# A change to a kernel

A Trainium2 kernel in raw Bass. Each change is traced through the code before it is run; then its result is given, and at the end why.

## The inputs

From the reference program:

~~~python
D_MODEL = 1024
BATCH = 1
SEQ = 256
DEPTH = 2
N_MIXERS = 2
N_A_LAYERS = (DEPTH + 1) // 2
N_B_LAYERS = DEPTH // 2
EPS = 1e-6
D_FF = ((8 * D_MODEL // 3 + 127) // 128) * 128
A_DK = 128
A_DV = 128
A_HEADS = D_MODEL // A_DK
A_CONV = 4
A_CHUNK = 64
B_HD = 64
B_HEADS = D_MODEL // B_HD
B_KV_HEADS = 4
B_WINDOW = 128
B_BLOCK = 128
DEPTH_2 = 1
HEAD_DIM = 64
ATTN_Q_HEADS = D_MODEL // (2 * HEAD_DIM)
ATTN_KV_HEADS = ATTN_Q_HEADS // 4
ATTN_GROUP = ATTN_Q_HEADS // ATTN_KV_HEADS
ATTN_WIDTH = ATTN_Q_HEADS * HEAD_DIM
KV_WIDTH = ATTN_KV_HEADS * HEAD_DIM
WINDOW = 128
BLOCK = 128
ROPE_THETA = 500000.0
ROT_DIM = HEAD_DIM // 4
RWKV_HEADS = D_MODEL // (2 * HEAD_DIM)
RWKV_WIDTH = RWKV_HEADS * HEAD_DIM
DECAY_RANK = 64
ICLR_RANK = 64
GATE_RANK = 128
N_BRANCH = 2
D_FF_2 = 4 * D_MODEL
PLE_DIM = 256
NORM_EPS = 1e-6
GN_EPS = 64e-5
O_Q = 0
O_K = O_Q + ATTN_WIDTH
O_V = O_K + KV_WIDTH
O_RWKV = O_V + KV_WIDTH
O_GATE = O_RWKV + RWKV_COLS
_drawn_inputs = setup_inputs
def setup_inputs(seed=0):
    out = dict(first_inputs(seed))
    for name, value in second_inputs(seed + 1).items():
        if name != "x":
            out[name + "_2"] = value
    return out
def setup_inputs(seed=0):
    import zlib
    import numpy as np
    out = dict(_drawn_inputs(seed))
    spreads = {}
    factors = {'ffn1_norm': 3.741,
     'ffn2_norm': 4.946,
     'a_out_norm': 4.998,
     'b_sinks': 8.577,
     'q_norm_2': 8.0,
     'k_norm_2': 8.0,
     'sink_2': 8.0,
     'w2_2': 4.435,
     'k_k_2': 4.038,
     'k_a_2': 3.266,
     'lnx_w_2': 3.857,
     'lnx_b_2': 8.0,
     'norm_ple_2': 26.328,
     'b_b_in': 6.519,
     'b_b_out': 6.877}
    for name, (base, spread) in spreads.items():
        noise = np.random.default_rng([zlib.crc32(name.encode()), seed]).standard_normal(out[name].shape)
        drawn = base * np.exp(spread * noise) if base else spread * noise
        out[name] = __import__('jax').numpy.asarray(drawn.astype(out[name].dtype))
    for name, factor in factors.items():
        out[name] = (out[name] * factor).astype(out[name].dtype)
    return out
~~~

## The kernel

This version passes the check below. Parts that the changes do not touch are left out, as marked.

~~~python
import numpy as np
import concourse.bass as bass
from concourse import mybir
F32 = mybir.dt.float32
F32R = mybir.dt.float32r
U32 = mybir.dt.uint32
ALU = mybir.AluOpType
ACT = mybir.ActivationFunctionType
AX = mybir.AxisListType
P = 128
T = 256
NB = T // P
D = 1024
KD = D // P
# ... lines 15 to 73 left out
    for lv in range(LEVELS - 1):
# ... lines 75 to 83 left out
ROWS_A = {}
ROWS_B = {}
def _rows():
# ... lines 87 to 94 left out
    for name, n in (("a_w_conv", 96), ("w0_2", 8), ("a0_2", 8), ("r_k_2", 8), ("a_out_norm", 1),
# ... lines 96 to 100 left out
JOBS = [("gu0", "narrow", 11), ("down0", "wide", 11), ("a_in", "narrow", 8), ("a_out", "wide", 4),
        ("gu1", "narrow", 11), ("down1", "wide", 11), ("gu2", "narrow", 11), ("down2", "wide", 11),
        ("b_in", "narrow", 3), ("b_out", "wide", 4), ("gu3", "narrow", 11), ("down3", "wide", 11),
        ("in2", "narrow", 9), ("up_attn", "wide", 2), ("up_rwkv", "wide", 2), ("out2", "wide", 4),
        ("ff1", "narrow", 8), ("ff2", "wide", 16), ("ple", "wide", 1), ("ple_gate", "wide", 4)]
PIECE_OF, FILL_OF, COUNT_OF = {}, {}, {}
_p = _f = 0
for _name, _kind, _n in JOBS:
    PIECE_OF[_name], FILL_OF[_name], COUNT_OF[_name] = _p, _f, _n
    _p += 2 * _n if _kind == "narrow" else _n
    _f += _n if _kind == "narrow" else 2
# ... lines 112 to 149 left out
def build(nc, A, out, stop=None):
# ... lines 151 to 166 left out
    sq = fixed.take("sq", [P, KD, T])
# ... lines 168 to 192 left out
    def column(name, i=0):
        if name == "both":
            return small[:, 48 + i:49 + i]
        if name in ROWS_A:
            return cols[:, ROWS_A[name][0] + i:ROWS_A[name][0] + i + 1]
        return cols[:, P + ROWS_B[name][0] + i:P + ROWS_B[name][0] + i + 1]
# ... lines 199 to 203 left out
    D_ps = nc.alloc_psum_tensor("dense_ps", [P, 4, 512], F32)
    M_ps = nc.alloc_psum_tensor("mixer_ps", [P, 4, 512], F32)
# ... lines 206 to 237 left out
    others = {"a_in": "a_w_in", "a_out": "a_w_out", "b_in": "b_w_in", "b_out": "b_w_out", "in2": "w_in_2",
# ... lines 239 to 244 left out
    jobs_of = {"ffn0": ["gu0", "down0"], "mixer_a": ["a_in", "a_out"], "ffn1": ["gu1", "down1"],
# ... lines 246 to 250 left out
    pieces_of = {n: 2 * c if k == "narrow" else c for n, k, c in JOBS}
# ... lines 252 to 258 left out
    BEFORE = {"mixer_a": "down0", "ffn1": "a_out", "ffn2": "down1", "mixer_b": "down2", "ffn3": "b_out",
# ... lines 260 to 267 left out
    FOLDED = [n for s in STAGES if s in LATE_SCALE for n in ([6, 7] if s == "hybrid" else [NORM[s]])]
# ... lines 269 to 274 left out
    wide_jobs = [n for n, k, _ in JOBS if k == "wide"]
# ... lines 276 to 288 left out
    HG = HEADS_A // GROUPS_A
    m = Map(nc, arena, end)
    qkv = m.take("qkv", [P, 24, T])
    z_gate = m.take("z_gate", [P, 8, T])
# ... lines 293 to 298 left out
    PARTS = ((("v_tok", 8), ("neg_lt", 8)), (("att_t", 8), ("q_dec", HG), ("k_dec", HG)), (("inv", 8), ("inv_t", 8)))
    def group_set(maps, g):
        return {n: m_.take(f"{n}{g}", [P, c, P]) for m_, part in zip(maps, PARTS) for n, c in part}
    assert (PIECE_OF["a_out"] + 3) % SLOTS == 0
    SET_A = (group_set((m, m, m), 0),
             group_set([Map(nc, at_, at_ + PIECE * 4) for at_ in (base, raw_at, arena - PIECE * 4)], 1))
    at = m.at
    o_hi = m.take("o_hi", [P, 8, T], F32R)
    o_lo = m.take("o_lo", [P, 8, T], F32R)
    after_o, m.at = m.at, at
    dec_t = m.take("dec_t", [P, 8, P])
# ... lines 310 to 314 left out
    state = m.take("state_a", [P, HG, P])
    rest = m.take("rest_a", [P, HG, P])
    sq_h = Map(nc, h_at, arena).take("sq_h", [P, 8, T])
    SQ_A = (sq, sq_h)
# ... lines 319 to 325 left out
    def banks(first, n, tensor=None):
        t = M_ps if tensor is None else tensor
        return t[:, first:first + n, :].rearrange("p b (s i) -> p (b s) i", i=P)
# ... lines 329 to 331 left out
    a_graw, a_sq, a_ss, a_ln, a_rs, a_norm = (sem(f"a_{n}") for n in ("graw", "sq", "ss", "ln", "rs", "norm"))
    a_gupto, a_grow, a_dsub, a_dexp, a_erow, a_turn, a_vtok, a_kdec, a_qdec = (
        sem(f"a_{n}") for n in ("gupto", "grow", "dsub", "dexp", "erow", "turn", "vtok", "kdec", "qdec"))
    a_kk, a_kq, a_att, a_lt, a_init, a_silu = (sem(f"a_{n}") for n in ("kk", "kq", "att", "lt", "init", "silu"))
    a_v0, a_vn0, a_s, a_state, a_ks, a_rest, a_v1, a_vn1, a_o, a_osq, a_oss, a_oln, a_ors, a_osplit = (
        sem(f"a_{n}") for n in ("v0", "vn0", "s", "state", "ks", "rest", "v1", "vn1", "o", "osq", "oss", "oln", "ors",
# ... lines 338 to 345 left out
    def quads(pe, bank, half, lhs, rhs):
        for s4 in range(4):
            for q in range(2):
                p_ = slice(64 * q, 64 * q + 64)
# ... lines 350 to 352 left out
    def inverse_pe(pe, nt_of, x, xt, y, ready, batch, last, beside=lambda lv: None):
        low, up = slice(64, P), slice(0, 64)
        for lv in range(LEVELS):
# ... lines 356 to 388 left out
    def inverse_act(act, y, batch, beside=lambda lv: None):
        beside(0)
        for lv in range(1, LEVELS):
            for half in range(2):
                act.wait_ge(y_mm, 14 * batch + 2 * lv + half + 1)
                act.activation(y[:, 4 * half:4 * half + 4, :], banks(half, 1), ACT.Copy).then_inc(y_kept, 1)
            beside(lv)
    def inverse_dve(dve, nt_of, x, xt, batch, last, beside=lambda lv: None):
        for lv in range(LEVELS):
            for half in range(2):
# ... lines 399 to 403 left out
                for i, (out_, name) in enumerate(((x, "merge"), (xt, "merge_t"))):
                    to = out_[:, 4 * half:4 * half + 4, :]
                    if lv == LEVELS - 1:
# ... lines 407 to 409 left out
                        rows_, cols_ = ((slice(64, P), slice(0, 64)), (slice(0, 64), slice(64, P)))[i]
                        data = banks(half, 1, D_ps) if i else banks(half, 1)
                        end_ = dve.tensor_copy(to[rows_, a:b, cols_], data[rows_, a:b, cols_])
                        continue
                    if lv == 0:
                        data = nt_of(half) if i else banks(half, 1)
                    else:
                        data = banks(half, 1, D_ps) if i else banks(half, 1)
                    end_ = dve.copy_predicated(out=blocks(to, lv, i), mask=merge_mask(name, lv),
# ... lines 419 to 425 left out
    def mixer_a_pe(pe, run_narrow, wide):
# ... lines 427 to 443 left out
        def square_sums(g, which, to):
            for k in range(2):
                last = pe.matmul(to[:, k, :], ones,
# ... lines 447 to 456 left out
        def values_turned(g, to):
            for h in range(HG):
                for b in range(NB):
                    last = pe.transpose(to[:, 2 * h + b, :], qkv[:, qkv_tile(2, g, h), P * b:P * b + P], ident)
            last.then_inc(a_turn, 1)
        def keys_turned(g, to):
            for h in range(HG):
                last = pe.transpose(to[:, h, :], qkv[:, qkv_tile(1, g, h), 0:P], ident)
# ... lines 465 to 471 stand in the diff
                    last = pe.matmul(to[:, 2 * h + b, :], qkv[:, qkv_tile(1, g, h), b_],
                                     qkv[:, qkv_tile(0 if with_q else 1, g, h), b_], start=True, stop=True)
            last.then_inc(a_kq if with_q else a_kk, 1)
        def first_values(g, to):
            for h in range(HG):
                last = pe.matmul(to[:, h, :], SET_A[g]["inv_t"][:, 2 * h, :], SET_A[g]["v_tok"][:, 2 * h, :],
                                 start=True, stop=True)
            last.then_inc(a_v0, 1)
        def states(g, to):
            pe.wait_ge(a_vn0, g + 1)
            pe.wait_ge(a_kdec, g + 1)
            for h in range(HG):
                last = pe.matmul(to[:, h, :], SET_A[g]["k_dec"][:, h, :], v_new[:, 0, h, :], start=True, stop=True)
            last.then_inc(a_s, 1)
        def state_keys(g, to):
            pe.wait_ge(a_state, g + 1)
            for h in range(HG):
                last = pe.matmul(to[:, h, :], qkv[:, qkv_tile(1, g, h), P:T], state[:, h, :], start=True, stop=True)
            last.then_inc(a_ks, 1)
        def second_values(g, to):
            pe.wait_ge(a_rest, g + 1)
            for h in range(HG):
                last = pe.matmul(to[:, h, :], SET_A[g]["inv_t"][:, 2 * h + 1, :], rest[:, h, :], start=True, stop=True)
            last.then_inc(a_v1, 1)
        def outputs(g, to):
            pe.wait_ge(a_vn1, g + 1)
            att_t, q_dec = SET_A[g]["att_t"], SET_A[g]["q_dec"]
            for h in range(HG):
                pe.matmul(to[:, 2 * h, :], v_new[:, 0, h, :], att_t[:, 2 * h, :], start=True, stop=True)
                pe.matmul(to[:, 2 * h + 1, :], v_new[:, 1, h, :], att_t[:, 2 * h + 1, :], start=True, stop=False)
                last = pe.matmul(to[:, 2 * h + 1, :], state[:, h, :], q_dec[:, h, :], start=False, stop=True)
            last.then_inc(a_o, 1)
        def output_sums(g, to):
            pe.wait_ge(a_osq, g + 1)
            for k in range(2):
                last = pe.matmul(to[:, k, :], ones, sq[:, 2 * k:2 * k + 2, :].rearrange("p a t -> p (a t)"),
                                 start=True, stop=True)
            last.then_inc(a_oss, 1)
        def beside_input(c, kt):
# ... lines 511 to 522 left out
                gate_rows(0)
            if (c, kt) == (7, 7):
                pe.wait_ge(a_gate[4], 1)
                pe.wait_ge(a_gate[5], 1)
                values_turned(0, banks(0, 2))
# ... lines 528 to 544 stand in the diff
            if lv == 3:
                gate_rows(1)
            if lv == 4:
                pe.wait_ge(a_ln, 4)
# ... lines 549 to 563 stand in the diff
        def inverse(g, beside):
            set_ = SET_A[g]
            inverse_pe(pe, lambda s_: set_["neg_lt"][:, s_, :], set_["inv"], set_["inv_t"], ly,
                       [[(a_vtok, g + 1), (a_lt, 2 * g + 1), (a_init, g + 1)], [(a_lt, 2 * g + 2)]], g, NEED_A, beside)
            for half in range(2):
                pe.wait_ge(inv_up, 14 * g + 13 + half)
        inverse(0, beside_first)
        pe.wait_ge(a_dsub, 2)
        pe.wait_ge(a_erow, 2)
# ... lines 573 to 592 stand in the diff
            act.wait_ge(a_conv, c + 1)
            act.activation(qkv[:, 4 * c:4 * c + 4, :], qkv[:, 4 * c:4 * c + 4, :], ACT.Silu).then_inc(a_silu, 1)
        def square(g, which):
            c = (2, 0)[which] + g
            act.wait_ge(a_silu, c + 1)
            act.activation(SQ_A[g][:, 4 * which:4 * which + 4, :], qkv[:, 4 * c:4 * c + 4, :], ACT.Square).then_inc(a_sq, 1)
        def conv(c):
            for i in range(4):
                ps = D_ps[:, 2 * ((f0 + c) % 2) + i // 2, T * (i % 2):T * (i % 2) + T]
                w = cols[:, P + ROWS_B["a_w_conv"][0] + 72 + i + 4 * c:P + ROWS_B["a_w_conv"][0] + 73 + i + 4 * c]
                last = act.activation(qkv[:, 4 * c + i, :], ps, ACT.Copy, scale=w)
# ... lines 604 to 606 left out
            if c == 2:
                act.wait_ge(ba_done, 1)
                act.activation(ba_fm[:, :], M_ps[0:16, 0, 0:T], ACT.Copy).then_inc(ba_kept, 1)
# ... lines 610 to 620 left out
        def roots(g, which):
            act.wait_ge(a_ln, 2 * g + which + 1)
            act.activation(squares_at(g, which), squares_at(g, which), ACT.Exp,
                           scale=-0.5).then_inc(a_rs, 1)
        def decays(g):
            act.wait_ge(a_dsub, g + 1)
            act.activation(dec_t[:, :, :], dec_t[:, :, :], ACT.Exp).then_inc(a_dexp, 1)
        def row_decays(g):
            act.wait_ge(a_dsub, g + 1)
            if g:
                act.wait_ge(a_qdec, g)
            act.activation(e_row[:, :, :], banks(2, 2).rearrange("p (h b) i -> p b h i", b=2)[:, 1],
                           ACT.Exp).then_inc(a_erow, 1)
        def z(c):
            act.activation(z_gate[:, 4 * c:4 * c + 4, :], D_ps[:, 2 * ((f0 + c) % 2):2 * ((f0 + c) % 2) + 2, :]
                           .rearrange("p a (k t) -> p (a k) t", t=T), ACT.Copy).then_inc(dense_drained, 1)
            if c == 0:
                logs(0, 0)
                logs(0, 1)
                roots(0, 0)
                act.wait_ge(a_gate[3], 1)
                act.activation(gates[:, G_CUM, :], M_ps[:, 0, 0:16], ACT.Copy)
                act.activation(gates[:, NEG_EG, :], M_ps[:, 0, 0:16], ACT.Exp).then_inc(a_gate[4], 1)
# ... lines 644 to 650 stand in the diff
            act.activation(sq[:, 0:4, :].rearrange("p a t -> p (a t)"), o_.rearrange("p a t -> p (a t)"),
                           ACT.Square).then_inc(a_osq, 1)
        def output_root(g):
            act.wait_ge(a_oss, g + 1)
            if g:
                act.wait_ge(a_osplit, 2)
            r2 = sq[:, 4:8, :].rearrange("p a t -> p (a t)")
# ... lines 658 to 662 left out
        for c in range(6):
            narrow("a_in", lambda _c, _q: conv(c), 0, c, 1, False)
# ... lines 665 to 671 left out
        narrow("a_in", lambda _c, _q: z(0), 0, 6, 1, False)
        act.wait_ge(a_gate[5], 1)
        act.activation(gates[:, K_DECAY, :], gates[:, K_DECAY, :], ACT.Exp).then_inc(a_gate[6], 1)
        decays(0)
        row_decays(0)
        narrow("a_in", lambda _c, _q: z(1), 0, 7, 1, True)
        def beside_first(lv):
            if lv == 0:
# ... lines 680 to 697 stand in the diff
            if lv == 3:
                splits(1)
            if lv == 4:
                output_square(0)
            if lv == 5:
# ... lines 703 to 705 left out
        act.wait_ge(dense_drained, 2 + f0 + COUNT_OF["a_in"])
        act.activation(z_gate[:, :, :], z_gate[:, :, :], ACT.Silu).then_inc(a_z, 1)
# ... lines 708 to 713 left out
    def mixer_a_pool(pool):
        pool.wait_ge(ba_turned, 1)
        pool.tensor_copy(SET_A[0]["inv"][:, :, :], over_mid(ident, 8))
        pool.tensor_copy(SET_A[0]["inv_t"][:, :, :], over_mid(ident, 8)).then_inc(a_init, 1)
        pool.wait_ge(piece_used, PIECE_OF["a_out"])
        pool.tensor_copy(SET_A[1]["inv"][:, :, :], over_mid(ident, 8))
        pool.tensor_copy(SET_A[1]["inv_t"][:, :, :], over_mid(ident, 8)).then_inc(a_init, 1)
    def mixer_a_dve(dve, link, narrow, splits, split_act):
        f0 = FILL_OF["a_in"]
        dve.memset(ba_hi[:, :, :].bitcast(F32), 0.0)
        link(dve.memset(ba_lo[:, :, :].bitcast(F32), 0.0))
        split_act(ba_raw[:, :, :], ba_hi[:, :, 0:16], ba_lo[:, :, 0:16]).then_inc(ba_ready, 1)
        def conv(c):
            dve.wait_ge(a_taps, c + 1)
            for tap in (1, 2, 3):
                for i in range(4):
                    ps = D_ps[:, 2 * ((f0 + c) % 2) + i // 2, T * (i % 2):T * (i % 2) + T - tap]
                    at_ = P + ROWS_B["a_w_conv"][0] + 24 * (3 - tap) + i + 4 * c
                    o_ = qkv[:, 4 * c + i, tap:T]
                    last = dve.scalar_tensor_tensor(out=o_, in0=ps, scalar=cols[:, at_:at_ + 1], in1=o_, op0=ALU.mult,
# ... lines 734 to 748 left out
        def tiles(part, g):
            return qkv[:, qkv_tile(part, g):qkv_tile(part, g) + HG, :]
        def of_gate(i, g, s_):
            return gates[:, i, 8 * g + s_:8 * g + s_ + 1]
        def key_norm(g):
            dve.wait_ge(a_rs, 2 * g + 1)
            dve.tensor_tensor(tiles(1, g), tiles(1, g), SQ_A[g][:, 0:4, :], ALU.mult).then_inc(a_norm, 1)
        def query_norm(g):
            dve.wait_ge(a_rs, 2 * g + 2)
            dve.scalar_tensor_tensor(out=tiles(0, g), in0=tiles(0, g), scalar=float(P) ** -0.5, in1=SQ_A[g][:, 4:8, :],
                                     op0=ALU.mult, op1=ALU.mult).then_inc(a_norm, 1)
# ... lines 760 to 764 left out
        def decay_less(g, systems):
            dve.wait_ge(a_grow, g + 1)
            for s_ in systems:
                last = dve.scalar_tensor_tensor(out=dec_t[:, s_, :], in0=banks(2, 2)[:, s_, :], scalar=of_gate(G_CUM, g, s_),
                                                in1=constant("neg_low"), op0=ALU.subtract, op1=ALU.add)
            if 7 in systems:
                last.then_inc(a_dsub, 1)
        def values_kept(g):
            dve.wait_ge(a_turn, 2 * g + 1)
            data = banks(0, 2) if g == 0 else banks(2, 2, D_ps)
            dve.tensor_copy(SET_A[g]["v_tok"][:, :, :], data).then_inc(a_vtok, 1)
        def lower(g):
            dve.wait_ge(a_kk, g + 1)
            dve.wait_ge(a_dexp, g + 1)
            for s_ in range(8):
                last = dve.scalar_tensor_tensor(out=SET_A[g]["neg_lt"][:, s_, :], in0=banks(2, 2, D_ps)[:, s_, :],
                                                scalar=of_gate(NBETA, g, s_), in1=dec_t[:, s_, :], op0=ALU.mult,
                                                op1=ALU.mult)
                if s_ % 4 == 3:
# ... lines 784 to 797 stand in the diff
            dve.tensor_tensor(v_new[:, 0, :, :], banks((2, 0)[g], 1), over_free(gate(BETA)[:, 4 * g:4 * g + 4, 0], P),
                              ALU.mult).then_inc(a_vn0, 1)
# ... lines 800 to 806 stand in the diff
        def second_values(g):
            dve.wait_ge(a_v1, g + 1)
            dve.tensor_tensor(v_new[:, 1, :, :], banks((2, 1)[g], 1), over_free(gate(BETA)[:, 4 * g:4 * g + 4, 1], P),
# ... lines 810 to 823 stand in the diff
        link(dve.tensor_tensor(gates[:, SOFT, :], gates[:, SOFT, :], gates[:, X_POS, :], ALU.add))
        link(dve.scalar_tensor_tensor(out=gate(G_LOG), in0=gate(SOFT), scalar=-1.0, in1=over_free(small[:, 0:8], 2),
                                      op0=ALU.mult, op1=ALU.mult))
        dve.nop().then_inc(a_gate[2], 1)
        gate_upto(0)
# ... lines 829 to 831 left out
        def beside_gates(c, q):
            key_norm(0)
            dve.wait_ge(a_gate[4], 1)
            dve.tensor_scalar(gates[:, NEG_EG, :], gates[:, NEG_EG, :], -1.0, None, ALU.mult)
            link(dve.tensor_tensor(gates[:, K_DECAY, :], M_ps[:, 0, 16:32], gates[:, G_CUM, :], ALU.subtract))
            dve.nop().then_inc(a_gate[5], 1)
# ... lines 838 to 873 stand in the diff
                        NEED_A, beside)
        inverse(0, beside_first)
        first_values(0)
        lower(1)
        inverse(1, beside_second)
        first_values(1)
# ... lines 880 to 885 stand in the diff
    att_turned, att_ptkept, att_o, att_out = (sem(f"att_{n}") for n in ("turned", "ptkept", "o", "out"))
    att_vturned, att_vtok = sem("att_vturned"), sem("att_vtok")
    att_mask = sem("att_mask")
    def att_buffers(m, tag):
        return {"score": m.take(f"score_{tag}", [P, 2, 4, T]), "p_t": m.take(f"p_t_{tag}", [P, 2, 4, NB, P])}
    def att_pe_steps(pe, groups, q_of, k_of, v_of, buf, base, masks, places, depth):
        score_at, turn_at, value_at = places
        def scores(n):
# ... lines 894 to 897 left out
            for b in range(2):
                o_ = score_at(n)[:, b, :].rearrange("p (t k) -> p t k", t=2)[:, :, 0:nk]
                pe.matmul(o_, masks["ident"][:, :], over_mid(masks["band"][:, g["band"], T - nk:T], 2), start=True, stop=False)
# ... lines 901 to 924 left out
    def att_masks_kept(act, masks):
        act.activation(masks["ident"][:, :], ident, ACT.Copy)
        for i, name in enumerate(masks["names"]):
            last = act.activation(masks["band"][:, i, :], constant(name), ACT.Copy)
        last.then_inc(att_mask, 1)
    def att_act_steps(act, groups, small_, buf, base, places):
# ... lines 931 to 939 left out
        def turned_kept(n):
            act.wait_ge(att_turned, base + n + 1)
            keep = slice(0, groups[n]["keys"] // P)
            act.activation(buf["p_t"][:, n % 2, :, keep, :],
                           turn_at(n).rearrange("p b (t k q) -> p (b t) k q", t=2, k=NB)[:, :, keep, :],
                           ACT.Copy).then_inc(att_ptkept, 1)
        return weights, turned_kept
    def att_dve_steps(dve, link, groups, small_, buf, o_hi_, o_lo_, split_act, base, places):
# ... lines 948 to 969 left out
        def kept(n):
            g = groups[n]
            dve.wait_ge(att_o, base + n + 1)
            o_ = value_at(n)[:, 0:2 * P].rearrange("p (k t) -> p k t", t=P)
            k2, t_ = slice(g["ot"], g["ot"] + 2), slice(P * g["blk"], P * g["blk"] + P)
            split_act(o_, o_hi_[:, k2, t_], o_lo_[:, k2, t_]).then_inc(att_out, 1)
# ... lines 976 to 992 left out
    def k_b(g, t):
        half = slice(64 * (t % 2), 64 * (t % 2) + 64)
# ... lines 995 to 998 left out
    def mixer_b_pe(pe, run_narrow, wide):
        scores, turned, values = att_pe_steps(pe, groups_b, q_b, k_b, v_b, buf_b, 0, masks_b, places_c(), 1)
        def keys_turned(c):
            if c:
                pe.wait_ge(att_ptkept, 2 * c)
            for b in range(NB):
                pe.transpose(M_ps[:, 3, P * b:P * b + P], qkv_b[:, 4 * c + 3, P * b:P * b + P], ident)
            pe.matmul(M_ps[:, 3, T:2 * T], constant("swap"), qkv_b[:, 4 * c + 2, :],
                      start=True, stop=True).then_inc(att_vturned, 1)
# ... lines 1008 to 1011 left out
        def beside_input(c, kt):
            if (c, kt) == (1, 2):
                pe.wait_ge(b_qkv, 1)
                keys_turned(0)
# ... lines 1016 to 1028 left out
            if (c, kt) == (2, 3):
                values(1)
                keys_turned(1)
# ... lines 1032 to 1037 left out
        def beside_output(at_):
            half, mid = at_ // 2, at_ % 2 == 0
            if half > 5:
                return
            if mid:
                if half:
                    turned_(half + 2)
                return
            if half:
                values(half + 2)
            if half < 4:
                if half == 0:
                    pe.wait_ge(b_qkv, 3)
                scores(half + 4)
        run_narrow("b_in", beside_input)
        wide("b_out", ao_hi_b, ao_lo_b, (att_out, lambda r: 2 * r + 2), quarter=beside_output, halves=True)
    def mixer_b_act(act, link, narrow, splits):
# ... lines 1055 to 1067 left out
        for i in range(4):
            last = act.activation(qkv_b[:, 8 + i, :], qkv_b[:, 8 + i, :], ACT.Identity,
                                  bias=column("b_b_in", ROW_B[2][i]))
# ... lines 1071 to 1078 left out
    def mixer_b_dve(dve, link, narrow, splits, split_act, before_norm, by_rms):
        f0, p0 = FILL_OF["b_in"], PIECE_OF["b_in"]
        top, shares, kept = att_dve_steps(dve, link, groups_b, small_b, buf_b, ao_hi_b, ao_lo_b, split_act, 0, places_c())
# ... lines 1082 to 1085 left out
        def biased(c):
            dve.wait_ge(dense_drained, 2 + f0 + c + 1)
            for i in range(4):
                last = dve.tensor_scalar(qkv_b[:, 4 * c + i, :], qkv_b[:, 4 * c + i, :],
                                         column("b_b_in", ROW_B[c][i]), None, ALU.add)
# ... lines 1091 to 1126 left out
        for e in range(2):
            wait_half(dve, "b_out", e)
            for k in range(4):
                ps = D_ps[:, 2 * ((f0 + e) % 2) + k // 2, T * (k % 2):T * (k % 2) + T]
                last = dve.scalar_tensor_tensor(out=xT[:, 4 * e + k, :], in0=ps, scalar=column("b_b_out", 4 * e + k),
# ... lines 1132 to 1224 left out
    c_sq, c_ss, c_rs, c_qk, c_rot, c_qkv, c_vturn = (sem(f"c_{n}") for n in ("sq", "ss", "rs", "qk", "rot", "qkv", "vturn"))
# ... lines 1226 to 1247 left out
    def hybrid_pe(pe, run_narrow, wide):
# ... lines 1249 to 1257 left out
        def rates(part, d, to):
            p_ = slice(64 * part, 64 * part + 64)
            for i in range(4):
                last = pe.matmul(to[:, i // 2, T * (i % 2):T * (i % 2) + T], lora[p_, d, P * i:P * i + P],
                                 zs[p_, 12, :], start=True, stop=True)
            last.then_inc(c_lora, 1)
        def norms():
            first = 2 * FOLDED.index(6)
            for which, src in enumerate((sq, sq_w)):
# ... lines 1267 to 1270 left out
        def beside_input(c, kt):
# ... lines 1272 to 1274 left out
            if (c, kt) == (2, 6):
                pe.wait_ge(c_sq, 1)
                five(ones_head, sq).then_inc(c_ss, 1)
# ... lines 1278 to 1318 left out
        def gram_quarter(i, n):
# ... lines 1320 to 1333 left out
            o_ = quarter_banks(n)
            for h in range(2):
                p_ = slice(64 * h, 64 * h + 64)
                if d == 0:
                    pe.matmul(o_[:, h, 0:2 * P], bk[p_, d, 0, b, :], ar_[p_, d, b, :, :].rearrange("p x t -> p (x t)"),
                              start=True, stop=True)
                else:
                    pe.matmul(o_[:, h, 0:P], ar_[p_, d, b, 0, :], bk[p_, d, 0, b, :], start=True, stop=True)
            if d == 1:
                for h in range(2):
                    p_ = slice(64 * h, 64 * h + 64)
# ... lines 1345 to 1393 left out
        def apply(i):
            gram_, ar_, x_, xt_ = GRAM[i % 2], AR[i % 2], X_R[i % 2], XT_R[i % 2]
            def quarter(n):
# ... lines 1397 to 1417 left out
            for d in range(2):
                o_ = D_ps[:, 0, P * d:P * d + P]
# ... lines 1420 to 1486 left out
    def hybrid_act(act, link, narrow, splits):
# ... lines 1488 to 1518 left out
        act.activation(sq[:, 0:5, :], qk[:, 0:5, :], ACT.Square).then_inc(c_sq, 1)
# ... lines 1520 to 1525 left out
        act.activation(sq[:, 0:5, :], sq[:, 0:5, :], ACT.Exp, scale=-0.5).then_inc(c_rs, 1)
# ... lines 1527 to 1551 left out
        def of_tile(name, i):
            at_ = (ROWS_A[name][0] if name in ROWS_A else P + ROWS_B[name][0]) + i
# ... lines 1554 to 1565 left out
        def decays(i, d):
            sign = 1.0 - 2.0 * d
            act.wait_ge(r_pq, i + 1)
            act.activation(e3[:, d, 0:2, :], pq[:, d, :, :], ACT.Exp, scale=-DECAY_RATE * sign)
            last = act.activation(e3[:, d, 2, :], pq[:, d, 0, :], ACT.Exp, scale=DECAY_RATE * sign)
            if d:
                last.then_inc(r_ex, 1)
        def turned(i):
            act.wait_ge(r_vturn, i + 1)
            act.activation(v_tok_r[:, :, :], D_ps[:, 2, 0:T].rearrange("p (b i) -> p b i", i=P),
                           ACT.Copy).then_inc(r_vtok, 1)
            act.wait_ge(r_bkt, i + 1)
            act.activation(bk_tok[:, :, :, :], D_ps[:, 3, :].rearrange("p (d x i) -> p d x i", d=2, x=2),
                           ACT.Copy).then_inc(r_bktok, 1)
# ... lines 1580 to 1608 left out
        def apply(i):
            for phase in range(2):
                act.wait_ge(r_w, 2 * i + phase + 1)
                act.activation(w_sys[:, :, :], banks(0, 1), ACT.Copy).then_inc(r_wk, 1)
            if i and i + 1 < RT:
                act.activation(XT_R[(i + 1) % 2][:, :, :], over_mid(ident, 8), ACT.Copy).then_inc(r_init, 1)
            act.wait_ge(r_y, i + 1)
            act.activation(y_n(i), D_ps[:, 1, 0:T], ACT.Copy).then_inc(r_yk, 1)
# ... lines 1617 to 1622 left out
        act.activation(gg[:, :, :], M_ps[:, 0:2, :].rearrange("p b (k t) -> p (b k) t", t=T), ACT.Copy).then_inc(c_g, 1)
# ... lines 1624 to 1633 left out
    def hybrid_dve(dve, link, narrow, splits, split_act, by_rms):
# ... lines 1635 to 1718 left out
        both = small_r[:, 16:32].rearrange("p (c b) -> p c b", b=2)
# ... lines 1720 to 1722 left out
        def of_tile(name, i):
            at_ = (ROWS_A[name][0] if name in ROWS_A else P + ROWS_B[name][0]) + i
# ... lines 1725 to 1731 left out
        def scans(i):
            if i:
                dve.wait_ge(r_ex, i)
            for d in range(2):
                for b in range(NB):
                    at_ = 16 + 2 * (4 * d + i) + b
# ... lines 1738 to 1885 left out
        split_act(zs[:, 0:2, :], rw_hi[:, 0:2, :], rw_lo[:, 0:2, :]).then_inc(r_split, 1)
        split_act(zs[:, 2:4, :], rw_hi[:, 2:4, :], rw_lo[:, 2:4, :]).then_inc(r_split, 1)
        splits(1)
        dve.wait_ge(r_split, 2)
        for e in range(2):
            wait_half(dve, "up_attn", e)
            k4 = slice(4 * e, 4 * e + 4)
            dve.tensor_tensor(merged[:, k4, :], product_of("up_attn", e), gts[:, k4, :], ALU.mult).then_inc(dense_drained, 1)
        splits(2)
        dve.wait_ge(dense_drained, 2 + FILL_OF["up_attn"] + 2)
        for e in range(2):
            wait_half(dve, "up_rwkv", e)
            dve.wait_ge(c_lsig, 5)
            for k in (4 * e, 4 * e + 2):
                k2 = slice(k, k + 2)
# ... lines 1901 to 1908 left out
                split_act(merged[:, k2, :], mg_hi[:, k2, :], mg_lo[:, k2, :]).then_inc(m_ready, 1)
# ... lines 1910 to 1919 left out
    def ple_dve(dve, link, splits, norm):
# ... lines 1921 to 1929 left out
        for e in range(2):
            dve.wait_ge(p_gate, e + 1)
            k4 = slice(4 * e, 4 * e + 4)
            link(dve.tensor_tensor(ple_gate[:, k4, :], ple_gate[:, k4, :], ple_out[:, k4, :], ALU.mult))
            dve.tensor_tensor(xT[:, k4, :], xT[:, k4, :], ple_gate[:, k4, :], ALU.add).then_inc(x_final, 1)
    with nc.Block() as block:
# ... lines 1936 to 2060 left out
        def _(pe):
# ... lines 2062 to 2065 left out
            def narrow(job):
                p0, f0 = PIECE_OF[job], FILL_OF[job]
                h0 = h_before(stage_of[job])
                def chunk(j, turn, first=False, beside=lambda c, r: None):
                    pair = (f0 + j) % 2
                    pe.wait_ge(dense_drained, f0 + j + 1 + 2 * turn)
                    for r in range(2):
                        p = p0 + 2 * j + r
                        pe.wait_ge(lo_ready, p + 1 + 4 * turn)
                        for k in range(4):
                            kt = 4 * r + k
                            if first and kt % 2 == 0:
                                pe.wait_ge(h_ready, h0 + kt // 2 + 1)
                            for nt in range(4):
                                def part(w):
                                    return w[:, p % SLOTS, 512 * k + P * nt:512 * k + P * nt + P]
                                o = D_ps[:, 2 * pair + nt // 2, T * (nt % 2):T * (nt % 2) + T]
                                last = three(o, part(w_hi), part(w_lo), h_hi[:, kt, :], h_lo[:, kt, :],
                                             start=kt == 0 and nt % 2 == 0, stop=kt == KD - 1 and nt % 2 == 1)
                            if k < 3:
                                beside(j, kt)
                        last.then_inc(piece_used, 1)
                        if first and r and stage_of[job] in LATE_SCALE and job != "in2":
                            norm(stage_of[job])
                        beside(j, 4 * r + 3)
                return chunk
# ... lines 2092 to 2108 left out
            def wide(job, mh, ml, ready=None, beside=lambda k: None, midway=lambda: None, halves=False,
                     quarter=lambda at_: None):
                p0, f0, n = PIECE_OF[job], FILL_OF[job], COUNT_OF[job]
                acc = M_ps if job in ("up_rwkv", "ple") else D_ps
                if job not in ("up_rwkv", "ple"):
                    pe.wait_ge(dense_drained, f0 if job in ("out2", "ple_gate") else f0 + 1 if halves else f0 + 2)
                for r in range(n):
                    p = p0 + r
                    pe.wait_ge(lo_ready, p + 1)
                    if ready:
                        pe.wait_ge(ready[0], ready[1](r))
                    final = r == n - 1
                    order = [(k, nt) for k in range(2) for nt in range(8)]
                    if r == 0 and halves:
                        order = [(k, nt) for e in range(2) for k in range(2) for nt in range(4 * e, 4 * e + 4)]
                    if final:
                        order = [(k, nt) for nt in range(8) for k in range(2)]
                    for at_, (k, nt) in enumerate(order):
                        kt = 2 * r + k
                        if r == 0 and halves and at_ == 8:
                            pe.wait_ge(dense_drained, f0 + 2)
                        pair = (f0 + nt // 4) % 2
                        o = acc[:, 2 * pair + nt % 4 // 2, T * (nt % 2):T * (nt % 2) + T]
                        w0 = 1024 * k + P * nt
                        last = three(o, w_hi[:, p % SLOTS, w0:w0 + P], w_lo[:, p % SLOTS, w0:w0 + P],
                                     mh[:, kt, :], ml[:, kt, :],
                                     start=kt == 0 and nt % 2 == 0, stop=kt == 2 * n - 1 and nt % 2 == 1)
                        if final and k == 1 and nt == 3:
                            last.then_inc(half_filled, 1)
                        if not final and at_ % 4 == 3:
                            quarter(4 * r + at_ // 4)
                        if not final and at_ == 7:
                            beside(2 * r)
                        if final and k == 1 and nt == 3:
                            midway()
                    last.then_inc(piece_used, 1)
                    beside(2 * r + 1)
            def norm(stage):
                if stage == "ffn0":
                    pe.wait_ge(const_loaded, 16)
                if stage in LATE_SCALE:
                    pe.wait_ge(sq_summed, 2 * FOLDED.index(NORM[stage]) + 2)
                    pe.matmul(M_ps[:, 0, 0:T], ones, sq[:, 0, :], start=True, stop=False)
                    pe.matmul(M_ps[:, 0, 0:T], ones, sq[:, 4, :], start=False, stop=True).then_inc(ss_ready, 1)
# ... lines 2153 to 2204 left out
        def _(pool):
            def folded(s, src, n, before):
                at_ = 2 * FOLDED.index(n)
                for half in range(2):
# ... lines 2209 to 2212 left out
                    pool.wait_ge(sq_folded, at_ + half + 1)
# ... lines 2214 to 2228 left out
        def _(act):
            link = Chain(act, sem("act_chain"))
            ahead = [0]
            def split_hi(turn=0, q=0):
# ... lines 2233 to 2237 left out
                act.activation(w_hi[:, p % SLOTS, :], raw[:, p % SLOTS, :], ACT.Copy).then_inc(hi_ready, 1)
            def splits(n):
                n = min(n, n_pieces - ahead[0])
                def turn(t):
                    for q in range(4):
                        split_hi(t, q)
                repeat(act, n // 4, turn)
                ahead[0] += n // 4 * 4
                for _ in range(n % 4):
                    split_hi()
                    ahead[0] += 1
            def narrow(job, body, links=0, first=0, n=None, close=True):
                n, p0 = n or COUNT_OF[job], PIECE_OF[job] + 2 * first
                if stage_of[job] in SPLIT_AHEAD:
                    lead = int(stage_of[job] in LATE_SCALE and first == 0)
                    if lead:
                        act.wait_ge(piece_used, p0 + 2)
                        body(0, 0)
                        split_hi(0, 0)
                        ahead[0] += 1
                    def turn(t):
                        for i in range(2):
                            c = lead + i
                            split_hi(t, 2 * i)
                            act.wait_ge(piece_used, p0 + 2 * c + 2 + 4 * t)
                            body(2 * t + c, c % 2)
                            split_hi(t, 2 * i + 1)
                    turns = (n - lead - 1) // 2 if close else (n - lead) // 2
                    repeat(act, turns, turn, link, links)
                    ahead[0] += 4 * turns
                    for c in range(lead + 2 * turns, n):
                        closing = close and c == n - 1
                        split_hi(0, 0)
                        ahead[0] += 1
                        act.wait_ge(piece_used, p0 + 2 * c + 2)
                        body(c, c % 2)
                        if not closing:
                            split_hi(0, 0)
                            ahead[0] += 1
                    return
                def turn(t):
                    for q in range(2):
                        split_hi(t, 2 * q)
                        split_hi(t, 2 * q + 1)
                        act.wait_ge(piece_used, p0 + 2 * q + 2 + 4 * t)
                        body(2 * t + q, q)
                repeat(act, n // 2, turn, link, links)
                ahead[0] += n // 2 * 4
                if n % 2:
                    split_hi(0, 0)
                    act.wait_ge(piece_used, p0 + 2 * n)
                    body(n - 1, (n - 1) % 2)
                    split_hi(0, 1)
                    ahead[0] += 2
# ... lines 2292 to 2345 left out
            act.activation(xT[:, 4:8, :], D_ps[:, :, 0:T], ACT.Copy).then_inc(dense_drained, 2)
# ... lines 2347 to 2380 left out
            for e in range(2):
                act.wait_ge(out_turned, e + 1)
                act.activation(y_tok[:, :, 512 * e:512 * e + 512], M_ps[:, 2 * e:2 * e + 2, :],
                               ACT.Copy).then_inc(out_kept, 1)
        @block.vector
        def _(dve):
            link = Chain(dve, sem("dve_chain"))
# ... lines 2388 to 2395 left out
            def splits(n):
                n = min(n, n_pieces - ahead[0])
                def turn(t):
                    for q in range(4):
                        split_lo(t, q)
                repeat(dve, n // 4, turn)
                ahead[0] += n // 4 * 4
                for _ in range(n % 4):
                    split_lo()
                    ahead[0] += 1
            def narrow(job, body, links=0, first=0, n=None, close=True):
                n, p0 = n or COUNT_OF[job], PIECE_OF[job] + 2 * first
                if stage_of[job] in SPLIT_AHEAD:
                    lead = int(stage_of[job] in LATE_SCALE and first == 0)
                    if lead:
                        dve.wait_ge(piece_used, p0 + 2)
                        body(0, 0)
                        split_lo(0, 0)
                        ahead[0] += 1
                    def turn(t):
                        for i in range(2):
                            c = lead + i
                            split_lo(t, 2 * i)
                            dve.wait_ge(piece_used, p0 + 2 * c + 2 + 4 * t)
                            body(2 * t + c, c % 2)
                            split_lo(t, 2 * i + 1)
                    turns = (n - lead - 1) // 2 if close else (n - lead) // 2
                    repeat(dve, turns, turn, link, 2 * links)
                    ahead[0] += 4 * turns
                    for c in range(lead + 2 * turns, n):
                        closing = close and c == n - 1
                        split_lo(0, 0)
                        ahead[0] += 1
                        dve.wait_ge(piece_used, p0 + 2 * c + 2)
                        body(c, c % 2)
                        if not closing:
                            split_lo(0, 0)
                            ahead[0] += 1
                    return
                def turn(t):
                    for q in range(2):
                        split_lo(t, 2 * q)
                        split_lo(t, 2 * q + 1)
                        dve.wait_ge(piece_used, p0 + 2 * q + 2 + 4 * t)
                        body(2 * t + q, q)
                repeat(dve, n // 2, turn, link, 2 * links)
                ahead[0] += n // 2 * 4
                if n % 2:
                    split_lo(0, 0)
                    dve.wait_ge(piece_used, p0 + 2 * n)
                    body(n - 1, (n - 1) % 2)
                    split_lo(0, 1)
                    ahead[0] += 2
            def split_act(full, hi, lo):
                link(dve.tensor_copy(hi, full))
                return dve.tensor_tensor(lo, full, hi.bitcast(F32), ALU.subtract)
# ... lines 2452 to 2460 left out
            def norm(stage):
# ... lines 2462 to 2472 left out
                for i in range(4):
# ... lines 2474 to 2478 left out
                    k2 = slice(2 * i, 2 * i + 2)
                    split_act(full3[:, i % 3, :, :], h_hi[:, k2, :], h_lo[:, k2, :]).then_inc(h_ready, 1)
# ... lines 2481 to 2487 left out
            def residual(job, scale):
                f0 = FILL_OF[job]
                for e in range(2):
# ... lines 2491 to 2495 left out
                    if e and next_stage(stage_of[job]) in ("mixer_a", "ple"):
                        dve.wait_ge(dense_drained, 2 + f0 + 2)
                        dve.tensor_tensor(sq[:, 4:8, :], xT[:, 4:8, :], xT[:, 4:8, :], ALU.mult).then_inc(sq_half, 1)
# ... lines 2499 to 2525 left out
            for s in STAGES[1:-1]:
# ... lines 2527 to 2530 left out
                if s in ("ffn0", "ffn1", "ffn2", "ffn3", "ffn4"):
                    up, down = jobs_of[s]
                    f0, c0 = FILL_OF[up], chunk_of[up]
                    def body(c, q):
# ... lines 2535 to 2542 left out
                        split_act(full2[:, q, :, :], g_hi[:, k, :], g_lo[:, k, :]).then_inc(g_ready, 1)
                    def body_square(c):
                        for b in range(2):
# ... lines 2546 to 2548 left out
                            split_act(full2[:, b, :, :], g_hi[:, k, :], g_lo[:, k, :]).then_inc(g_ready, 1)
# ... lines 2550 to 2593 left out
~~~

## The check

Each version is built for the chip and then run in the instruction-level simulator with its race detector on. The run must end, and the outputs must be finite and agree with the reference within bounds. A version can fail by a data race, a semaphore race, a deadlock, NaN or inf, wrong values, a read of memory that it has not written, or a refusal by the build. The simulator fills memory that was never written with NaN and refuses most reads of bytes that still belong to an earlier tile.

## Change 1, to the kernel above

~~~diff
--- before.py
+++ after.py
@@ -465,7 +465,7 @@
             last.then_inc(a_turn, 1)
         def gram(g, with_q):
             pe.wait_ge(a_norm, 2 * g + 1 + with_q)
-            to = banks(0 if with_q else 2, 2, D_ps)
+            to = banks(2, 2, M_ps if with_q else D_ps)
             for h in range(HG):
                 for b in range(NB):
                     b_ = slice(P * b, P * b + P)
@@ -528,17 +528,16 @@
         run_narrow("a_in", beside_input)
         pe.wait_ge(dense_drained, 2 + FILL_OF["a_in"] + COUNT_OF["a_in"])
         gram(0, False)
+        pe.wait_ge(a_dsub, 1)
+        pe.wait_ge(a_erow, 1)
         gram(0, True)
         def beside_first(lv):
             if lv == 0:
                 keys_turned(0, banks(2, 1, D_ps))
+            if lv == 2:
                 pe.wait_ge(a_att, 1)
-            if lv == 1:
-                pe.wait_ge(a_dsub, 1)
-                pe.wait_ge(a_erow, 1)
                 pe.wait_ge(a_sq, 3)
                 square_sums(1, 0, M_ps[:, 2:4, :])
-            if lv == 2:
                 pe.wait_ge(a_kdec, 1)
                 pe.wait_ge(a_sq, 4)
                 square_sums(1, 1, D_ps[:, 2:4, :])
@@ -549,15 +548,15 @@
                 values_turned(1, banks(2, 2, D_ps))
         def beside_second(lv):
             if lv == 0:
+                keys_turned(1, banks(2, 1, D_ps))
+                states(0, banks(3, 1, D_ps))
+            if lv == 1:
+                state_keys(0, banks(3, 1, D_ps))
+            if lv == 2:
                 pe.wait_ge(a_att, 2)
-                states(0, banks(3, 1))
-                keys_turned(1, banks(2, 1))
-            if lv == 1:
-                state_keys(0, banks(3, 1))
-            if lv == 2:
-                pe.wait_ge(a_kdec, 2)
                 second_values(0, banks(2, 1))
             if lv == 3:
+                pe.wait_ge(a_kdec, 2)
                 outputs(0, banks(2, 2, D_ps))
             if lv == 4:
                 output_sums(0, M_ps[:, 2:4, :])
@@ -573,20 +572,21 @@
         first_values(0, banks(2, 1))
         pe.wait_ge(a_vtok, 2)
         gram(1, False)
+        pe.wait_ge(a_vn0, 1)
         gram(1, True)
         inverse(1, beside_second)
         first_values(1, banks(0, 1))
         states(1, banks(1, 1))
         state_keys(1, banks(0, 1))
-        def beside_output(k):
-            if k == 0:
+        def beside_output(at_):
+            if at_ == 0:
                 second_values(1, banks(1, 1))
-            if k == 1:
+            if at_ == 1:
                 pe.wait_ge(a_oln, 1)
                 outputs(1, banks(2, 2))
-            if k == 2:
+            if at_ == 2:
                 output_sums(1, M_ps[:, 0:2, :])
-        wide("a_out", o_hi, o_lo, (a_osplit, lambda r: r + 1), beside_output)
+        wide("a_out", o_hi, o_lo, (a_osplit, lambda r: max(r + 1, 2)), quarter=beside_output)
     def mixer_a_act(act, link, narrow, splits):
         f0 = FILL_OF["a_in"]
         def silu(c):
@@ -644,7 +644,7 @@
                 roots(0, 1)
         def state_kept(g):
             act.wait_ge(a_s, g + 1)
-            act.activation(state[:, :, :], banks((3, 1)[g], 1), ACT.Copy).then_inc(a_state, 1)
+            act.activation(state[:, :, :], banks((3, 1)[g], 1, (D_ps, M_ps)[g]), ACT.Copy).then_inc(a_state, 1)
         def output_square(g):
             act.wait_ge(a_o, g + 1)
             o_ = (D_ps, M_ps)[g][:, 2:4, :]
@@ -680,18 +680,16 @@
                 act.wait_ge(piece_used, PIECE_OF["a_in"] + 2 * COUNT_OF["a_in"])
                 square(1, 0)
                 square(1, 1)
-            if lv == 1:
+            if lv == 2:
                 logs(1, 0)
-            if lv == 2:
-                roots(1, 0)
             if lv == 3:
                 logs(1, 1)
+                roots(1, 0)
             if lv == 4:
                 roots(1, 1)
-            if lv == 5:
-                decays(1)
             if lv == 6:
                 row_decays(1)
+                decays(1)
         def beside_second(lv):
             if lv == 0:
                 state_kept(0)
@@ -784,14 +782,14 @@
                     last.then_inc(a_lt, 1)
         def attention(g):
             dve.wait_ge(a_kq, g + 1)
-            dve.tensor_tensor(SET_A[g]["att_t"][:, :, :], banks(0, 2, D_ps), dec_t[:, :, :], ALU.mult).then_inc(a_att, 1)
+            dve.tensor_tensor(SET_A[g]["att_t"][:, :, :], banks(2, 2), dec_t[:, :, :], ALU.mult).then_inc(a_att, 1)
             dve.wait_ge(a_erow, g + 1)
             dve.tensor_tensor(SET_A[g]["q_dec"][:, :, :], tiles(0, g)[:, :, P:T], e_row[:, :, :],
                               ALU.mult).then_inc(a_qdec, 1)
         def key_decay(g):
             dve.wait_ge(a_turn, 2 * g + 2)
             dve.wait_ge(a_gate[6], 1)
-            dve.tensor_tensor(SET_A[g]["k_dec"][:, :, :], banks(2, 1, (D_ps, M_ps)[g]),
+            dve.tensor_tensor(SET_A[g]["k_dec"][:, :, :], banks(2, 1, D_ps),
                               over_free(gate(K_DECAY)[:, 4 * g:4 * g + 4, 0], P), ALU.mult).then_inc(a_kdec, 1)
         def first_values(g):
             dve.wait_ge(a_v0, g + 1)
@@ -800,7 +798,7 @@
         def remaining(g):
             dve.wait_ge(a_ks, g + 1)
             for h in range(HG):
-                last = dve.scalar_tensor_tensor(out=rest[:, h, :], in0=banks((3, 0)[g], 1)[:, h, :],
+                last = dve.scalar_tensor_tensor(out=rest[:, h, :], in0=banks((3, 0)[g], 1, (D_ps, M_ps)[g])[:, h, :],
                                                 scalar=of_gate(NEG_EG, g, 2 * h + 1),
                                                 in1=SET_A[g]["v_tok"][:, 2 * h + 1, :], op0=ALU.mult, op1=ALU.add)
             last.then_inc(a_rest, 1)
@@ -810,14 +808,15 @@
                               ALU.mult).then_inc(a_vn1, 1)
         def finished(g):
             dve.wait_ge(a_ors, g + 1)
-            o_ = tiles(2, g)
-            link(dve.tensor_tensor(o_, banks(2, 2, (D_ps, M_ps)[g]).rearrange("p (h b) i -> p h (b i)", b=2), sq[:, 4:8, :],
-                                   ALU.mult))
             dve.wait_ge(a_z, 1)
-            link(dve.scalar_tensor_tensor(out=o_, in0=o_, scalar=column("a_out_norm"), in1=z_gate[:, 4 * g:4 * g + 4, :],
-                                          op0=ALU.mult, op1=ALU.mult))
-            k4 = slice(4 * g, 4 * g + 4)
-            split_act(o_, o_hi[:, k4, :], o_lo[:, k4, :]).then_inc(a_osplit, 2)
+            for e in range(2):
+                o_ = tiles(2, g)[:, 2 * e:2 * e + 2, :]
+                k2 = slice(4 * g + 2 * e, 4 * g + 2 * e + 2)
+                link(dve.tensor_tensor(o_, banks(2 + e, 1, (D_ps, M_ps)[g]).rearrange("p (h b) i -> p h (b i)", b=2),
+                                       sq[:, 4 + 2 * e:6 + 2 * e, :], ALU.mult))
+                link(dve.scalar_tensor_tensor(out=o_, in0=o_, scalar=column("a_out_norm"), in1=z_gate[:, k2, :],
+                                              op0=ALU.mult, op1=ALU.mult))
+                split_act(o_, o_hi[:, k2, :], o_lo[:, k2, :]).then_inc(a_osplit, 1)
         for c in range(6):
             narrow("a_in", lambda _c, _q: conv(c), 0, c, 1, False)
         dve.wait_ge(a_gate[1], 1)
@@ -838,36 +837,31 @@
             decay_less(0, range(8))
             query_norm(0)
         narrow("a_in", beside_gates, 0, 6, 1, False)
-        narrow("a_in", lambda _c, _q: None, 0, 7, 1, True)
-        values_kept(0)
+        narrow("a_in", lambda _c, _q: values_kept(0), 0, 7, 1, True)
         lower(0)
         def beside_first(lv):
-            if lv == 0:
-                attention(0)
             if lv == 1:
                 key_decay(0)
+                attention(0)
+            if lv == 2:
                 gate_upto(1)
-            if lv == 3:
-                key_norm(1)
             if lv == 4:
                 decay_less(1, range(4))
             if lv == 5:
                 decay_less(1, range(4, 8))
+                key_norm(1)
             if lv == 6:
-                query_norm(1)
                 dve.wait_ge(piece_used, PIECE_OF["a_out"])
                 values_kept(1)
+                query_norm(1)
         def beside_second(lv):
             if lv == 0:
-                attention(1)
+                key_decay(1)
             if lv == 1:
                 remaining(0)
+                attention(1)
             if lv == 2:
-                key_decay(1)
-            if lv == 3:
                 second_values(0)
-            if lv == 5:
-                splits(1)
         def inverse(g, beside):
             set_ = SET_A[g]
             inverse_dve(dve, lambda half: set_["neg_lt"][:, 4 * half:4 * half + 4, :], set_["inv"], set_["inv_t"], g,
@@ -880,6 +874,7 @@
         finished(0)
         remaining(1)
         second_values(1)
+        splits(1)
         finished(1)
         splits(2)
     att_scores, att_max, att_exp, att_p = (sem(f"att_{n}") for n in ("scores", "max", "exp", "p"))
~~~

### Trace

1. The hunks in order.
- `gram`: the query gram moves from D banks 0-1 to M banks 2-3.
- PE first half: `a_dsub`/`a_erow` waits precede `gram(0, True)`; both group 1 square sums stand at lv 2.
- PE second half: `keys_turned(1)` goes to D 2, `states(0)`/`state_keys(0)` to D 3; the `a_att` and `a_kdec` waits move.
- After inverse 0: `a_vn0 >= 1` before `gram(1, True)`. `a_out` uses `quarter` and waits `max(r + 1, 2)` on `a_osplit`.
- ACT: `state_kept(0)` reads D 3; logs, roots and decays change level.
- DVE: `attention` reads M 2-3, `key_decay` D 2, `remaining(0)` D 3; `finished` works in halves of two tiles; `values_kept(0)` enters the chunk 7 body; `splits(1)` moves after `second_values(1)`.

2. Does `gram(0, True)` overwrite live rows in M 2-3? Those banks hold `gate_rows(0)`, read by `decay_less(0)` (`a_dsub` 1) and `row_decays(0)` (`a_erow` 1). PE waits for both. Neither producer needs the query gram, and `query_norm(0)` was already issued on DVE. Closed by the two added waits.

3. Does removing `a_att` from lv 0 expose D 0-1? The query gram no longer goes there. Chunk 7 of `a_in` uses pair (13 + 7) % 2 = 0, banks 0-1, and the `dense_drained` wait after `run_narrow` covers its drain. `keys_turned(0)` writes D 2, where kk slots 0-3 were read by `lower(0)`; the `a_lt` 1 wait in the first level covers that bank. Closed.

4. First-half lv 2: `square_sums(1, 0)` to M 2-3 waits `a_att` 1, the read of the query gram. `square_sums(1, 1)` to D 2-3 waits `a_kdec` 1 for D 2; D 3 was read before `a_lt` 2. DVE issues `key_decay(0)` then `attention(0)` at lv 1, and their inputs `a_turn` 2, `a_kq` 1 and `a_erow` 1 are earlier on PE and ACT. No cycle here.

5. Can `gate_rows(1)` at PE lv 3 overwrite M 2-3 before `logs(1, 0)`, now at ACT lv 2, has read them? ACT issues lv 2's `beside` before the `y_kept` copies of lv 3, so a PE placement after those waits is covered. The body of `gate_rows` and the point where `inverse_pe` calls `beside` are left out, so the wait that decides it is not printed. The remaining consumer is explicit: lv 4 waits `a_ln` 4 before `values_turned(1)` into D 2-3, and ACT issues `logs(1, 1)` at lv 3. This place stays unproven.

6. Group 1 in the first half. `gate_upto(1)` at DVE lv 2 precedes PE's rows at lv 3; `decay_less(1)` follows at lv 4-5, giving `a_dsub` 2; ACT's `row_decays(1)`, `decays(1)` come at lv 6. `dec_t` is rewritten on DVE after `lower(0)` and `attention(0)` read it. `e_row` is rewritten after `a_qdec` 1. `key_norm(1)` at lv 5 needs `a_rs` 3 (ACT lv 3), and `query_norm(1)` needs 4 (ACT lv 4). Both are issued in time.

7. After inverse 0: `first_values(0)` fills M 2 after `a_dsub` 2, `a_erow` 2. `gram(1, False)` to D 2-3 follows `a_vtok` 2, the drain of the turned values. `gram(1, True)` fills M 2-3 after `a_vn0` 1. DVE issues `first_values(0)` before `lower(1)`, so there is no circular wait.

8. Second half, D 2-3. `keys_turned(1)` into D 2 and `states(0)` into D 3 replace kk, read by `lower(1)`; both `a_lt` waits (3 and 4) belong to the first level's `ready` list. ACT reads D 3 (`a_state` 1) before `state_keys(0)` refills it. `remaining(0)` reads it, and `a_rest` 1 is waited inside `second_values(0)`, before `outputs(0)` at lv 3. D 2 is covered by `a_kdec` 2.

9. Second half, M 2-3. `second_values(0)` into M 2 waits `a_att` 2, and DVE issues `attention(1)` at lv 1. `outputs(0)` waits `a_vn1` 1, so `output_sums(0)` into M 2-3 at lv 4 finds both banks read. Turn counts: values 1, keys 2, values 3, keys 4, matching `2 * g + 1` and `2 * g + 2`.

10. Could moving `splits(1)` behind `second_values(1)` deadlock? That step needs `a_v1` 2, issued by PE in `quarter(0)` of `wide` r = 0, which needs `lo_ready` for piece 49 (22 + 11 + 16). The printed `narrow` with `close=True` does one split in the last chunk. With the four slots that the `4 * turn` stepping and the slot assertion fit, chunk 7 opens by splitting piece 33 + 14 + 3 = 50. Thus 49 and 50 are ready and the moved split is 51, needed first at r = 2. All three steps of `beside_output` fall in r = 0 (at 0, 1, 2 of four quarters). The cycle does not form.

11. `a_osplit` now rises by one per half. `max(r + 1, 2)` gives 2, 2, 3, 4: r = 0 waits for both halves of group 0, so D 2-3 (pair 21 % 2 = 1) are fully read before `wide` writes nt 0-3 there. r = 2 reads tiles 4-5 after count 3, and r = 3 tiles 6-7 after 4. `output_root(1)`'s `a_osplit` 2 still means that all of `finished(0)` ran.

12. `finished` shapes: `banks(2 + e, 1)` is [128, 4, 128], rearranged to [128, 2, 256], matching `sq[:, 4 + 2 * e:6 + 2 * e, :]` and `z_gate[:, k2, :]`. `link` separates each dependent pair. Each instruction has at most one PSUM tensor input, within the Trainium skill's PSUM page limit for VectorE.

13. `wide` tail in M: `second_values(1)` to M 1 follows `a_state` 2 through `a_rest` 2; `outputs(1)` to M 2-3 follows `a_oln` 1; `output_sums(1)` to M 0-1 follows `a_vn1` 2 through `a_osq` 2. The dense sums accumulate in D, so the interleaved starts, which clear bits per bank as the Trainium skill's PSUM page states, touch none of them.

14. `values_kept(0)` in chunk 7's body waits `a_turn` 1; PE issues that turn at (7, 7) after `a_gate[5]`, already given by DVE in chunk 6. The inverse still waits `a_vtok`.

15. No printed line fails. The riskiest access is `gate_rows(1)` over the sums that `logs(1, 0)` reads, resting on ACT's order or an unprinted wait; the riskiest printed one, `states(0)` into D 3, is closed by `a_lt` 4. The forecast is a pass, with a data race as the main alternative.

Verdict before the run: it passes the check (chance of passing: 70 in 100).

### Result

The version passed the check. It also gave the right result on a Trainium2 chip.

## Why change 1 passed

A near version failed with a data race:

~~~text
PsumBankConflict: PSUM bank conflict (core 0): PE WRITE(dense_ps) and the earlier DVE READ(dense_ps) both use PSUM bank 3, partitions 0-31, and nothing orders them: the earlier instruction is DVE instruction #338 and engine PE is only synchronized with DVE instructions through #337.
Prior Instruction I-14730 : DVE TensorTensor out=[dt.float32@qkv_75_set+4608:[[6144, 128], [1, 512]]] in=[dt.float32@dense_ps_set+1536:[[2048, 128], [1, 512]], dt.float32@sq_61_set+1536:[[2048, 128], [1, 512]]] op=AluOpType.mult  update:S[dve_chain]++1
[cut]
~~~

From that version to this one:

~~~diff
--- before.py
+++ after.py
@@ -587,5 +587,5 @@
             if at_ == 2:
                 output_sums(1, M_ps[:, 0:2, :])
-        wide("a_out", o_hi, o_lo, (a_osplit, lambda r: r + 1), quarter=beside_output)
+        wide("a_out", o_hi, o_lo, (a_osplit, lambda r: max(r + 1, 2)), quarter=beside_output)
     def mixer_a_act(act, link, narrow, splits):
         f0 = FILL_OF["a_in"]
~~~

The most fragile place is the start of `wide("a_out", ...)`. `FILL_OF["a_out"]` is 11 + 2 + 8 = 21, so `pair = (f0 + nt // 4) % 2` puts `nt` 0-3 in D banks 2 and 3 already at r = 0. Those banks still hold group 0's outputs. `finished(0)` now reads them by halves: `banks(2 + e, 1, ...)` takes bank 2 for e = 0 and bank 3 for e = 1, and each half raises `a_osplit` by only 1.

`max(r + 1, 2)` makes r = 0 wait for both halves. Later values are 2, 3, 4, so only r = 0 differs from the near version.

There `r + 1` let r = 0 start after the first half. That suffices for operand tiles 0-1 but not for bank 3. The message names this read: `dense_ps_set+1536` is 3 * 512, bank 3, and `sq_61_set+1536` is tile 6, `4 + 2 * e` with e = 1. PE was ordered only through DVE #337, and the read is #338.

The kernel before the change waited `r + 1` too, but `finished` raised `a_osplit` by 2 after reading all of D 2-3, so one increment event covered both banks. The deciding rule is in the code and the message; the Trainium skill's PSUM page adds that two engines in one bank and quadrant at once collide.

The trace in hindsight. The forecast was right. Step 11 decided it: it recounted `pair 21 % 2 = 1`, the sequence 2, 2, 3, 4, and found that r = 0 must wait until D 2-3 are fully read. Step 5 left `gate_rows(1)` over M 2-3 unproven because the inside of `inverse_pe` is left out; step 8 relied on the same left-out lines for where the `a_lt` waits fall before `states(0)`. Step 10 inferred four slots and how far ahead the splits run. The clean run found no race or deadlock at these places, and the chip run gave the right result.

To carry over. When a consumer is split into halves that each raise a semaphore, check every wait on it for buffer reuse as well as operand readiness: here the first half readied r = 0's operands while the second half was still to read a bank that r = 0 overwrites.
